# A change to a kernel

A Trainium2 kernel in Tile. Each change is traced through the code before it is run; then its result is given, and at the end why.

## The inputs

From the reference program:

~~~python
D_MODEL = 2048
BATCH = 1
SEQ = 256
DEPTH = 1
RMS_EPS = 1e-6
RWKV_WIDTH = D_MODEL // 2
RWKV_HEAD = 64
RWKV_HEADS = RWKV_WIDTH // RWKV_HEAD
DECAY_RANK = 64
AAA_RANK = 64
GATE_RANK = 160
RWKV_GN_EPS = 64e-5
S5_WIDTH = D_MODEL // 2
S5_GROUP = 16
S5_GROUPS = S5_WIDTH // S5_GROUP
S5_STATE = 64
DT_MIN = 1e-3
DT_MAX = 1e-1
N_GROUPS = 4
EXPERTS_PER_GROUP = 8
N_EXPERTS = N_GROUPS * EXPERTS_PER_GROUP
TOP_K_INNER = 2
D_EXPERT = D_MODEL // 4
RWKV_SPLITS = [RWKV_WIDTH, 2 * RWKV_WIDTH, 3 * RWKV_WIDTH, 3 * RWKV_WIDTH + DECAY_RANK, 3 * RWKV_WIDTH + DECAY_RANK + AAA_RANK]
RWKV_COLS = 3 * RWKV_WIDTH + DECAY_RANK + AAA_RANK + GATE_RANK
IN_SPLITS = [RWKV_COLS, RWKV_COLS + S5_WIDTH, RWKV_COLS + S5_WIDTH + D_MODEL]
IN_COLS = RWKV_COLS + S5_WIDTH + 2 * D_MODEL
kernel_name = "hybrid_rwkv7_s5_hmoe_block"
~~~

The reference program's inputs, by name, type and shape:

~~~text
x: float32 [1, 256, 2048]
norm_mix_g: float32 [1, 2048]
w_in: float32 [1, 2048, 8480]
rwkv_mu: float32 [1, 3360]
rwkv_w0: float32 [1, 1024]
rwkv_w_up: float32 [1, 64, 1024]
rwkv_a0: float32 [1, 1024]
rwkv_a_up: float32 [1, 64, 1024]
rwkv_g_up: float32 [1, 160, 1024]
rwkv_k_k: float32 [1, 1024]
rwkv_k_a: float32 [1, 1024]
rwkv_r_k: float32 [1, 16, 64]
rwkv_ln_w: float32 [1, 1024]
rwkv_ln_b: float32 [1, 1024]
rwkv_w_out: float32 [1, 1024, 2048]
s5_lam_re: float32 [1, 64, 64]
s5_lam_im: float32 [1, 64, 64]
s5_log_step: float32 [1, 64]
s5_b_re: float32 [1, 64, 64, 16]
s5_b_im: float32 [1, 64, 64, 16]
s5_c_re: float32 [1, 64, 16, 64]
s5_c_im: float32 [1, 64, 16, 64]
s5_d: float32 [1, 1024]
s5_w_glu_v: float32 [1, 1024, 2048]
s5_w_glu_g: float32 [1, 1024, 2048]
w_out: float32 [1, 2048, 2048]
norm_ffn_g: float32 [1, 2048]
router_group_w: float32 [1, 2048, 4]
router_group_b: float32 [1, 4]
router_expert_w: float32 [1, 2048, 32]
router_expert_b: float32 [1, 32]
moe_w_gate: float32 [1, 32, 2048, 512]
moe_w_up: float32 [1, 32, 2048, 512]
moe_w_down: float32 [1, 32, 512, 2048]
norm_final_g: float32 [2048]
~~~

## The kernel

This version passes the check below. Parts that the changes do not touch are left out, as marked.

~~~python
import math
from contextlib import ExitStack
import concourse.bass as bass
import concourse.tile as tile
from concourse import mybir
from concourse.masks import make_identity
from concourse._compat import with_exitstack
F32 = mybir.dt.float32
F32R = mybir.dt.float32r
I32 = mybir.dt.int32
AF = mybir.ActivationFunctionType
OP = mybir.AluOpType
AX = mybir.AxisListType
# ... lines 14 to 16 left out
D = 2048
W = 1024
NE = 32
# ... lines 20 to 28 left out
for _n, _w in (("mixg", 16), ("ffng", 16), ("mu", 27), ("w0", 8), ("a0", 8), ("kk", 8), ("ka", 8),
# ... lines 30 to 33 left out
class Timeline:
# ... lines 35 to 38 left out
    def _cells(self, ap):
# ... lines 40 to 42 left out
        ext = sum(st * (k - 1) for st, k in ap.ap[1:])
# ... lines 44 to 52 left out
    def run(self, eng, cost, outs, ins, after=0.0, own=0.0):
# ... lines 54 to 76 left out
class Paced:
    def __init__(self, eng, kind, tl):
        self._e, self._k, self._tl = eng, kind, tl
        self.after = 0.0
    def __getattr__(self, name):
        f = getattr(self._e, name)
        def g(*a, **k):
            aps = [x for x in a if hasattr(x, "tensor")]
            outs = [k[n] for n in ("out", "accum_out") if k.get(n) is not None]
            if not (a and "out" in k):
                outs.append(aps.pop(0)) if "out" not in k else None
            ins = aps + [x for n, x in k.items() if n not in ("out", "accum_out") and hasattr(x, "tensor")]
# ... lines 89 to 104 left out
            else:
                fast = name in ("tensor_scalar", "tensor_copy", "memset")
                c = 0.07 + n * (0.52e-3 if fast else 6.3e-3 if name == "reciprocal" else 1.04e-3)
# ... lines 108 to 112 left out
        return g
_BLOCKS = (["u%d" % j for j in range(8)] + ["lora", "xg"] + [c + str(j) for c in "rkv" for j in range(8)] +
           ["ga%d" % j for j in range(16)] + ["gb%d" % j for j in range(16)])
@with_exitstack
def hybrid_block(ctx: ExitStack, tc: tile.TileContext, x, win, win32, par, lora, gup, sb, sc, wglu, wro, wout,
                 rw, rb, mg, mu_, md, fing, out):
    nc = tc.nc
    ctx.enter_context(tc.manual_schedule())
    cp = ctx.enter_context(tc.tile_pool(name="cp", bufs=1))
    ar = ctx.enter_context(tc.tile_pool(name="ar", bufs=1))
    psA = ctx.enter_context(ExitStack())
    pm = psA.enter_context(tc.tile_pool(name="pm", bufs=1, space=PSUM))
    sf = psA.enter_context(tc.tile_pool(name="sf", bufs=1))
    sw = psA.enter_context(tc.tile_pool(name="sw", bufs=1))
# ... lines 127 to 133 stand in the diff
            DBG(nc, name, ap, shape)
    def slot(name, dtype=F32):
        cnt[0] += 1
        live[0] += 1
        assert live[0] <= NA, name
        dbg("alloc", f"{name}_{cnt[0]}", None)
        return ar.tile([128, 2048], dtype, tag="a", bufs=NA, name=f"{name}_{cnt[0]}")
    def half(name, dtype=F32):
        cnt[0] += 1
        return ar.tile([128, 1024], dtype, tag="b", bufs=NB + 1, name=f"{name}_{cnt[0]}")
    def free(n=1):
        live[0] -= n
    def room(n):
        return live[0] + n <= NA
    def stile(shape, tag, bufs=2, dtype=F32):
        cnt[0] += 1
        return pools[0].tile(shape, dtype, tag=tag, bufs=bufs, name=f"{tag}_{cnt[0]}")
# ... lines 151 to 153 left out
                                                       (nc.gpsimd, "pool")))
    halves = []
    rkv = lambda hf: ["%s%d" % (c, 4 * hf + j) for c in "rkv" for j in range(4)]
    blocks = lambda c, n: ["%s%d" % (c, j) for j in range(n)]
    r0, r1, gb_ = rkv(0), rkv(1), blocks("gb", 16)
    ORDER = (["u0", "u1", "lora"] + r0[:4] + ["u2"] + r0[4:8] + ["u3"] + r0[8:] + ["u4", "xg", "w32", "u5"] +
             gb_[:5] + ["u6"] + gb_[5:10] + ["u7"] + gb_[10:] + r1 + blocks("ga", 16) + blocks("glu", 16) + blocks("ro", 8))
    for n in ORDER:
        if n == "w32":
            halves.append((win32, 512))
            continue
        w = wglu[int(n[3:])] if n[:3] == "glu" else wro[int(n[2:])] if n[:2] == "ro" else win[_BLOCKS.index(n)]
        halves += [(w[:, 0:1024], 1024), (w[:, 1024:2048], 1024)]
    for n in range(4):
# ... lines 168 to 196 stand in the diff
        def __init__(self):
            self.pos = self.nd = self.nh = 0
            self.raw, self.hi, self.lo = {}, {}, {}
            self.there, self.free, self.end = [], [], {}
        def load(self, upto):
            while self.nd < min(upto, len(halves)):
                src, w = halves[self.nd]
                t = half("wr")
                d = t[:, :w] if len(src.shape) == 2 else t.rearrange("p (k c) -> p k c", k=2)
                nc.sync.dma_start(d, src)
                self.raw[self.nd] = t
                clk["dma"] = max(clk["dma"], self.free[self.nd - NB] if self.nd >= NB else 8.0) + 1.5
                self.there.append(clk["dma"] + 2.0)
                self.nd += 1
        def make(self, n, tag):
            w = halves[n][1]
            t = sw.tile([128, 1024], F32R, tag=tag, bufs=NW + 1, name=f"{tag}{n}")
# ... lines 214 to 216 left out
        def next(self):
            i = self.pos
            self.end[i - 1] = clk["pe"]
            while self.nh < min(i + NW + 1, len(halves)):
                n = self.nh
                self.load(n + NB)
                raw = self.raw.pop(n)
                act.after = dve.after = max(self.end.get(n - NW - 1, 0.0), self.there[n])
                t, w = self.make(n, "wh")
                act.copy(t[:, :w], raw[:, :w])
                self.hi[n] = t
                t, w = self.make(n, "wl")
                dve.tensor_tensor(t[:, :w], raw[:, :w], self.hi[n].bitcast(F32)[:, :w], op=OP.subtract)
                act.after = dve.after = 0.0
                self.lo[n] = t
                self.free.append(clk["dve"])
                self.nh += 1
            self.pos += 1
            return self.hi.pop(i), self.lo.pop(i)
    def split(hi, lo, src):
        act.copy(hi, src)
        dve.tensor_tensor(lo, src, hi.bitcast(F32), op=OP.subtract)
    hv = Halves()
    def mm3(ps, w, a, start, stop):
        for i, (x_, y_) in enumerate(((0, 0), (0, 1), (1, 0))):
            pe.matmul(ps, lhsT=w[x_], rhs=a[y_], start=start and i == 0, stop=stop and i == 2)
    xt = [slot("x") for _ in range(2)]
    for i in range(2):
        nc.sync.dma_start(xt[i], x[i * 128:(i + 1) * 128, :])
    hv.load(NB - 1)
    prm = cp.tile([128, NPC], F32, name="prm")
# ... lines 248 to 250 left out
    ident = cp.tile([128, 128], F32, name="ident")
    make_identity(nc, ident)
    jp = half("jp")[:, :128]
    pool.iota(jp, pattern=[[1, 128]], base=0, channel_multiplier=-1, allow_small_or_imprecise_dtypes=True)
    iot = cp.tile([128, T], F32, name="iot")
    pool.iota(iot, pattern=[[1, T]], base=0, channel_multiplier=0, allow_small_or_imprecise_dtypes=True)
    mask = cp.tile([128, 2, 128], F32, name="mask")
    dve.tensor_scalar(mask[:, 0], jp, 0.0, None, op0=OP.is_gt)
    dve.tensor_scalar(mask[:, 1], jp, 0.0, None, op0=OP.is_ge)
    bones = cp.tile([128, 128], F32, name="bones")
# ... lines 261 to 263 left out
    bmean = cp.tile([128, 128], F32, name="bmean")
    dve.tensor_scalar(bmean, bones, 1.0 / 64, None, op0=OP.mult)
    hsel = cp.tile([128, 4, 8], F32, name="hsel")
# ... lines 267 to 270 left out
    hsel_t = cp.tile([8, 4, 128], F32, name="hsel_t")
    cst = cp.tile([128, 8], F32, name="cst")
    for i, v in enumerate((RMS_EPS, GN_EPS, MAGIC, math.pi / 2, 1.0)):
        dve.memset(cst[:, i:i + 1], v)
    c_rms, c_gn, c_magic, c_hpi = (cst[:, i:i + 1] for i in range(4))
    dvd = cp.tile([128, 64], F32, name="dvd")
    om_mu = dvd[:, 0:27]
    dve.tensor_scalar(om_mu, P("mu", 0, 27), -1.0, 1.0, op0=OP.mult, op1=OP.add)
    om_ka = dvd[:, 32:40]
    dve.tensor_scalar(om_ka, P("ka", 0, 8), -1.0, 1.0, op0=OP.mult, op1=OP.add)
    def pmm():
        cnt[0] += 1
        return pm.tile([128, 512], F32, tag="mm", bufs=2, name=f"mm_{cnt[0]}")
    def ps5():
        cnt[0] += 1
        return pm.tile([128, 512], F32, tag="s5", bufs=3, name=f"s5_{cnt[0]}")
    def psd():
        cnt[0] += 1
        return pm.tile([128, 512], F32, tag="sd", bufs=3, name=f"sd_{cnt[0]}")
    hT = [[slot("hT", F32R) for _ in range(2)] for _ in range(2)]
    def hk(k):
        return [t[k // 8][:, (k % 8) * 256:(k % 8 + 1) * 256] for t in hT]
    ps = psd()
    for b in range(4):
        pe.transpose(ps[:8, b * 128:(b + 1) * 128], hsel[:, b], ident)
    dve.tensor_copy(hsel_t.rearrange("p a b -> p (a b)"), ps[:8])
    def rstd(ss, eps_ap, scale):
        r = stile([128, 1], "rs", 4)
        act.activation(r, ss, AF.Sqrt, bias=eps_ap, scale=scale)
        dve.reciprocal(r, r)
        return r
    xs, rr = [], []
    for i in range(2):
        sq = slot("sq")
        ss = stile([128, 1], "ss", 4)
        act.activation(sq, xt[i], AF.Square, accum_out=ss)
        xs.append(sq)
        rr.append(ss)
    for i in range(2):
        r = rstd(rr[i], c_rms, 1.0 / D)
        for g in range(4):
            cs = slice(g * 512, (g + 1) * 512)
            dve.tensor_scalar(xs[i][:, cs], xt[i][:, cs], r, None, op0=OP.mult)
    hr = slot("hr")
    for g in range(4):
        for i in range(2):
            ps = psd()
            for j in range(4):
                pe.transpose(ps[:, j * 128:(j + 1) * 128], xs[i][:, (4 * g + j) * 128:(4 * g + j + 1) * 128], ident)
# ... lines 320 to 325 left out
            split(hi, lo, w_)
    del xt, xs, hr
    free(5)
    done = set()
    def proj(ncol=128):
        ps = pmm()
        if ncol == 32:
            w = hv.next()
# ... lines 334 to 339 left out
        yield from block([hk(k) for k in range(16)], ps)
# ... lines 341 to 346 left out
    def block(acts, ps):
        n = len(acts)
        for k in range(n):
            if k % 8 == 0:
                w = hv.next()
# ... lines 352 to 356 left out
    def s5():
        Cc = slot("Cc")
        nc.gpsimd.dma_start(Cc, sc)
        c = {n: stile([128, 32], "c5" + n, 1) for n in
             ("step", "re", "th", "rho", "fh", "fl", "f", "t0", "t1", "t2", "cs", "sn", "kr", "ki")}
# ... lines 362 to 368 left out
        dve.tensor_scalar(n_, c["th"], 1.0 / TWO_PI, MAGIC, op0=OP.mult, op1=OP.add)
        dve.tensor_scalar(n_, n_, MAGIC, None, op0=OP.subtract)
        P1, P2, P3 = 6.28125, 0.0019350051879882812, 3.0199159819567e-07
        r_ = c["t1"]
        dve.scalar_tensor_tensor(r_, n_, -P1, c["th"], op0=OP.mult, op1=OP.add)
        dve.scalar_tensor_tensor(r_, n_, -P2, r_, op0=OP.mult, op1=OP.add)
        dve.scalar_tensor_tensor(r_, n_, -P3, r_, op0=OP.mult, op1=OP.add)
# ... lines 376 to 379 left out
        act.activation(c["cs"], c["t2"], AF.Sin, bias=c_hpi, scale=-1.0)
        dve.tensor_mul(c["cs"], c["cs"], c["rho"])
        dve.tensor_scalar(c["cs"], c["cs"], 1.0, None, op0=OP.subtract)
# ... lines 383 to 386 left out
        dve.reciprocal(c["t0"], c["t0"])
        yield 0
        dve.tensor_mul(c["kr"], c["cs"], lre)
# ... lines 390 to 393 left out
        dve.tensor_mul(c["t2"], c["cs"], lim)
        dve.tensor_sub(c["ki"], c["ki"], c["t2"])
        dve.tensor_mul(c["ki"], c["ki"], c["t0"])
        dve.tensor_scalar(c["f"], r_, 1.0 / TWO_PI, None, op0=OP.mult)
        dve.tensor_scalar(c["fh"], c["f"], MAGIC / 65536, None, op0=OP.add)
        dve.tensor_scalar(c["fh"], c["fh"], MAGIC / 65536, None, op0=OP.subtract)
# ... lines 400 to 402 left out
        CR, tmp = slot("CR"), slot("ctmp")
# ... lines 404 to 418 left out
        dve.scalar_tensor_tensor(CINv, CINv, -1.0, tv, op0=OP.mult, op1=OP.subtract)
        free(2)
        yield 0
        ring, vring = slot("ring"), slot("vring")
# ... lines 423 to 427 left out
        def tables(q):
            E = ring[:, q % 3 * 512:q % 3 * 512 + 512].rearrange("p (a t) -> p a t", a=2)
            act.activation(E[:, 0], iot, AF.Copy, scale=c["fh"][:, q:q + 1])
            act.activation(E[:, 1], iot, AF.Identity, scale=c["f"][:, q:q + 1], bias=c_magic)
            yield E
            dve.scalar_tensor_tensor(E[:, 0], E[:, 1], MAGIC, E[:, 0], op0=OP.subtract, op1=OP.subtract)
            dve.scalar_tensor_tensor(E[:, 0], iot, c["fl"][:, q:q + 1], E[:, 0], op0=OP.mult, op1=OP.subtract)
            yield
            act.activation(E[:, 1], E[:, 0], AF.Identity, bias=c_magic)
# ... lines 437 to 478 left out
        prods, yps = {}, {}
# ... lines 480 to 524 left out
    def rwkv(hf):
# ... lines 526 to 563 left out
            dve.scalar_tensor_tensor(blk(k1, b), blk(k_, b), col("kk", b), pw[:, T:], op0=OP.mult, op1=OP.mult)
# ... lines 565 to 580 left out
        act.activation(PP, IP, AF.Exp, scale=-C0)
        yield 0
        act.activation(IP, IP, AF.Exp, scale=C0)
        sfac = stile([128, 4], "sfac")
        act.activation(sfac, fac, AF.Exp, scale=-C0)
        act.activation(mid, mid, AF.Exp, scale=C0)
        yield 0
        for b in B4:
            act.activation(blk(k2, b), blk(a_, b), AF.Identity, scale=col("ka", b),
                           bias=om_ka[:, 4 * hf + b:4 * hf + b + 1])
# ... lines 591 to 613 left out
        for i, (src, c) in enumerate(((v_, 0), (v_, 1), (BK[:, :1024], 0), (BK[:, 1024:], 0))):
# ... lines 615 to 636 left out
        def scores(dst, c, which, mk):
            pss = [psd(), psd()]
            for x, (b, ki, a) in enumerate(which):
                for hp in range(2):
                    pr = slice(64 * hp, 64 * hp + 64)
# ... lines 642 to 651 left out
        def upto(dst, c):
# ... lines 653 to 662 left out
        for bb in range(4):
            pr = slice(32 * bb, 32 * bb + 32)
# ... lines 665 to 692 left out
        for c in range(2):
# ... lines 694 to 697 left out
            R = slot("R")
            yield from upto(R, c)
            if c:
                free()
# ... lines 702 to 704 left out
            for h in range(8):
                pe.matmul(Gp[:, 64 * h:64 * h + 64], lhsT=KA[:, (h % 2 * 4 + h // 2) * 128:(h % 2 * 4 + h // 2 + 1) * 128], rhs=VT[c][:, 64 * h:64 * h + 64],
                          start=(h == 0), stop=False, skip_group_check=True)
            if c:
                for b in B4:
                    pe.matmul(Gp[:, 128 * b:128 * b + 128], lhsT=ar4[:, 2 * b + c, 0], rhs=Sb[:, b],
                              start=False, stop=False, skip_group_check=True)
            pool.memset(U, 0.0)
            Up = psd()
            for bb in range(4):
                pr = slice(32 * bb, 32 * bb + 32)
                act.copy(Gs[pr], Gp[pr])
                yield Gs[pr]
                for h in range(8):
                    pe.matmul(Up[pr, 64 * h:64 * h + 64], lhsT=TL[pr, m_of(h)], rhs=Gs[pr, 64 * h:64 * h + 64],
                              start=(h == 0), stop=True, skip_group_check=True)
                act.copy(U[pr], Up[pr])
                yield U[pr]
                if bb < 3:
                    pn = slice(32 * bb + 32, 32 * bb + 64)
                    for h in range(8):
                        pe.matmul(Gp[pn, 64 * h:64 * h + 64], lhsT=mat(AB, h)[:, pn],
                                  rhs=U[:, 64 * h:64 * h + 64], start=False, stop=True, skip_group_check=True)
            if c == 0:
                Sp = psd()
                for h in range(8):
                    o = Sp[64 * (h % 2):64 * (h % 2) + 64, 64 * (h // 2):64 * (h // 2) + 64]
                    hs = slice(64 * h, 64 * h + 64)
                    pe.matmul(o, lhsT=BT[:, hs], rhs=U[:, hs], start=True, stop=False)
                    pe.matmul(o, lhsT=KT[:, hs], rhs=VT[0][:, hs], start=False, stop=True)
                for hp in range(2):
                    pr = slice(64 * hp, 64 * hp + 64)
                    dve.tensor_mul(Sb[pr, :, pr], Sp[pr, 0:256].rearrange("p (b i) -> p b i", b=4),
                                   sfac[pr, :, None].to_broadcast([64, 4, 64]))
            yp = psd()
            for b in B4:
                yo = yp[:, 128 * b:128 * b + 128]
                for hp in range(2):
                    h = 2 * b + hp
                    hs = slice(64 * h, 64 * h + 64)
                    o = yo[64 * hp:64 * hp + 64]
                    pe.matmul(o, lhsT=U[:, hs], rhs=rv(h, 0), start=True, stop=False, skip_group_check=True)
                    pe.matmul(o, lhsT=VT[c][:, hs], rhs=rv(h, 1), start=False, stop=not c,
                              skip_group_check=True)
                if c:
                    pe.matmul(yo, lhsT=Sb[:, b], rhs=ar4[:, 2 * b + c, 1], start=False, stop=True,
                              skip_group_check=True)
            act.copy(YY.rearrange("p (b c t) -> p b c t", b=4, c=2)[:, :, c],
                     yp.rearrange("p (b t) -> p b t", b=4))
            free()
        yield YY
        free(4)
        dbg("y%d" % hf, YY, [128, 1024])
        if hf == 0:
            St["yf"] = slot("Yf")
        q1 = slot("gn")[:, :1024]
        gut = slot("gu")
# ... lines 762 to 764 left out
        for i in range(2):
            hs = slice(512 * i, 512 * i + 512)
# ... lines 767 to 769 left out
            act.activation(q1[:, hs], YY[:, hs], AF.Square)
# ... lines 771 to 775 left out
        nrm = stile([8, T], "nrm", 1)
        act.activation(nrm, pn[:8, :T], AF.Sqrt, bias=c_gn[:8], scale=1.0 / 64)
        dve.reciprocal(nrm, nrm)
        yield nrm, gu1
        for b in B4:
# ... lines 781 to 786 left out
            act.activation(blk(YY, b), blk(YY, b), AF.Identity, scale=col("lnw", b), bias=col("lnb", b))
# ... lines 788 to 792 left out
        free(3)
        done.add(("y", hf))
# ... lines 795 to 797 left out
    def shift(dst, ps, mcol, M=128):
        mu = P("mu", mcol)[:M]
        act.activation(dst, ps[:M, :T], AF.Copy, scale=om_mu[:M, mcol:mcol + 1])
        dve.scalar_tensor_tensor(dst[:, 1:], ps[:M, :T - 1], mu, dst[:, 1:], op0=OP.mult, op1=OP.add)
# ... lines 802 to 804 left out
    def front():
        St["u"] = slot("u")
# ... lines 807 to 809 left out
        LORA = {"lora": ("lw", 24, AF.Tanh, 128, 64), "xg": ("xg1", 25, AF.Sigmoid, 128, 128),
                "w32": ("xg2", 26, AF.Sigmoid, 32, 32)}
        def put(n, ps):
# ... lines 813 to 816 left out
            elif n[0] == "u":
                j = int(n[1:])
                act.copy(St["u"][:, j * T:(j + 1) * T], ps[:, :T])
            elif n[0] == "g":
                i, j = "ab".index(n[1]), int(n[2:])
                act.copy(sgj(i, j), ps[:, :T])
# ... lines 823 to 825 left out
                if j % 8 == 7 and i == 1:
                    nc.sync.dma_start(sgd[j // 8], sg[i][j // 8])
                    free()
            else:
                ti, (hf, b) = "rkv".index(n[0]), divmod(int(n[1:]), 4)
                t, o = ((St["rk", hf], 0), (St["rk", hf], 1024), (St["vb", hf], 0))[ti]
                shift(t[:, o + b * T:o + (b + 1) * T], ps, 8 * ti + 4 * hf + b)
            done.add(n)
# ... lines 834 to 837 left out
        def glu():
            flush()
            while "z" not in done or not room(2):
                yield "drain"
            z = (slot("zh", F32R), slot("zl", F32R))
            for i in range(2):
                hs = slice(i * 1024, (i + 1) * 1024)
                split(z[0][:, hs], z[1][:, hs], St["u"][:, hs])
            free()
            for h in range(2):
                sg[1][h] = slot("sg")
                nc.sync.dma_start(sg[1][h], sgd[h])
            zk = [[t[:, k * T:(k + 1) * T] for t in z] for k in range(8)]
            def put(j, pv, pg):
                tg = stile([128, T], "tg")
# ... lines 853 to 855 left out
            for j in range(16):
# ... lines 857 to 860 left out
                late.append(lambda a=(j, pv, pg): put(*a))
                yield
            free(2)
        for n in ORDER:
# ... lines 865 to 867 left out
            if need:
                flush()
                while not room(len(need)):
                    yield "drain"
            for p_ in need:
                if p_ == "sg":
                    sg["ab".index(n[1])][int(n[2:]) // 8] = slot("sg")
                else:
                    St[p_] = slot(p_[0])
            ps = yield from proj(32 if n == "w32" else 128)
            late.append(lambda n=n, ps=ps: put(n, ps))
            yield
        flush()
        free(4)
        yield from glu()
        flush()
        while ("y", 1) not in done:
            yield "drain"
        Y = (slot("Yh", F32R), slot("Yl", F32R))
        for i in range(2):
            hs = slice(i * 1024, (i + 1) * 1024)
            split(Y[0][:, hs], Y[1][:, hs], St["yf"][:, hs])
        free()
        mh = [[slot("mix", F32R) for _ in range(2)] for _ in range(2)]
        St["mix"] = lambda k: [t[k // 8][:, (k % 8) * T:(k % 8 + 1) * T] for t in mh]
        yk = [[t[:, k * T:(k + 1) * T] for t in Y] for k in range(8)]
        def put_mix(j, ps):
            tg = stile([128, T], "tg")
            dve.tensor_mul(tg, sgj(0, j), ps[:, :T])
            dve.tensor_add(tg, tg, sgj(1, j))
            late.append(lambda: split(*St["mix"](j), tg))
        for j in range(16):
            if j % 2:
                xw.issue(min(xw.n + 1, PRE))
            ps = pmm() if j % 2 else ps5()
            for _ in block(yk, ps):
                pass
            late.append(lambda j=j, ps=ps: put_mix(j, ps))
        flush()
        flush()
        free(6)
    class Side:
        def __init__(self, gen):
            self.gen, self.ready, self.alive, self.eng = gen, 0.0, True, "pe"
        def advance(self):
            try:
                d = next(self.gen)
# ... lines 915 to 927 left out
    s5_side = Side(s5())
    sides = [Side(heads()), s5_side]
    stuck = 0
    for tok in front():
        now = clk["pe"]
        sides.sort(key=lambda s_: (s_ is s5_side) != (St.get("q", 0) < 32 * (now - Z0) / (Z1 - Z0)))
        if tok == "drain":
            stuck = 0 if any(s_.can(now) and s_.advance() for s_ in sides) else stuck + 1
            clk["pe"] += 0.2 * (stuck > 0)
            assert stuck < 200, (live[0], sorted(map(str, done)))
            continue
        while any(s_.can(clk["pe"]) and clk["pe"] < now + SIDE and clk["dve"] <= clk["pe"] + LEAD and
                  clk["act"] <= clk["pe"] + LEAD and s_.advance() for s_ in sides):
# ... lines 941 to 949 stand in the diff
    nc.gpsimd.dma_start(rwt, rw)
    rbt = cp.tile([128, 36], F32, name="rbt")
    nc.gpsimd.dma_start(rbt, rb.to_broadcast([128, 36]))
    dve.tensor_mul(rwt, rwt, P("ffng", 0, 16)[:, :, None].to_broadcast([128, 16, 36]))
    ssp = cp.tile([128, 2, 4], F32, name="ssp")
    pl = psd()
    def after(n, pss):
# ... lines 957 to 970 stand in the diff
        yield
        for i in range(2):
            for j in range(4):
                pe.matmul(pl[:, i * 36:(i + 1) * 36], lhsT=xT[i][:, j * 128:(j + 1) * 128], rhs=rwt[:, 4 * n + j],
                          start=(n == 0 and i == 0 and j == 0), stop=(n == 3 and j == 3), skip_group_check=True)
# ... lines 976 to 982 stand in the diff
        for kh in range(8):
            w = hv.next()
            next(prev, None)
            if kh % 3 == 2:
                xw.issue(xw.n + 1)
            for i in range(2):
                for kk in range(2):
                    k = 2 * kh + kk
                    a = [t[:, i * 128:(i + 1) * 128] for t in mix(k)]
                    wk = [t[:, kk * 512:(kk + 1) * 512] for t in w]
                    for x_, y_ in ((0, 0), (0, 1), (1, 0)):
                        pe.matmul(pss[i], lhsT=a[x_], rhs=wk[y_], start=(k == 0 and x_ + y_ == 0),
                                  stop=(k == 15 and x_ == 1))
# ... lines 996 to 1003 stand in the diff
    act.activation(rr, rr, AF.Sqrt, bias=c_rms, scale=1.0 / D)
    dve.reciprocal(rr, rr)
    lg = cp.tile([128, 2, 36], F32, name="lg")
    for i in range(2):
        dve.scalar_tensor_tensor(lg[:, i], pl[:, i * 36:(i + 1) * 36], rr[:, i], rbt, op0=OP.mult, op1=OP.add)
    next(prev, None)
    free()
    psA.close()
    St.clear()
    del mix
    psB = ctx.enter_context(ExitStack())
    pq = psB.enter_context(tc.tile_pool(name="pq", bufs=1, space=PSUM))
    pools[0] = psB.enter_context(tc.tile_pool(name="sB", bufs=1))
# ... lines 1017 to 1022 stand in the diff
    pool.memset(onesm, 1.0)
    R = lambda n, w: stile([128, 2] + list(w), "ro_" + n, 1)
    bc = lambda ap, *w: ap.to_broadcast([128, 2] + list(w))
    def first_max(src, w, nm):
        m = R(nm + "m", [1])
        dve.tensor_reduce(m, src, axis=AX.X, op=OP.max)
        eq = R(nm + "e", [w])
        dve.tensor_tensor(eq, src, bc(m, w), op=OP.is_lt)
        dve.scalar_tensor_tensor(eq, eq, 100.0, bc(iot[:, None, 0:w], w), op0=OP.mult, op1=OP.add)
        ix = R(nm + "i", [1])
        dve.tensor_reduce(ix, eq, axis=AX.X, op=OP.min)
        oh = R(nm + "o", [w])
        dve.tensor_tensor(oh, bc(iot[:, None, 0:w], w), bc(ix, w), op=OP.is_equal)
# ... lines 1036 to 1046 left out
    dve.tensor_reduce(sel, selp.rearrange("p i g e -> p i e g"), axis=AX.X, op=OP.add)
    m1, oh1 = first_max(sel, 8, "a")
    sel2 = R("sel2", [8])
    dve.scalar_tensor_tensor(sel2, oh1, -1e30, sel, op0=OP.mult, op1=OP.add)
# ... lines 1051 to 1058 left out
    pp = pst("tr", 2)
    pe.matmul(pp[:, 0:32], lhsT=mask[:, 0], rhs=asg[:, 0], start=True, stop=True)
    pe.matmul(pp[:, 32:64], lhsT=onesm, rhs=asg[:, 0], start=True, stop=False)
    pe.matmul(pp[:, 32:64], lhsT=mask[:, 0], rhs=asg[:, 1], start=False, stop=True)
    pos = R("pos", [32])
    dve.scalar_tensor_tensor(pos, pp[:, 0:64].rearrange("p (i e) -> p i e", i=2), 1.0, asg, op0=OP.add, op1=OP.mult)
    dve.tensor_scalar(pos, pos, 1.0, None, op0=OP.subtract)
    dbg("pos", pos, [128, 64])
    gts = R("gts", [32])
    gtr = R("gtr", [32, 2])
    ovd = dr.tile([NE, 128, 2], F32, name="ovd")
    def weights():
        gs = R("gs", [1])
        dve.tensor_reduce(gs, ge, axis=AX.X, op=OP.add)
        gp = R("gp", [1])
        dve.reciprocal(gp, gs)
        w1 = R("w1", [1])
        dve.tensor_scalar(w1, e2, 1.0, None, op0=OP.add)
        dve.reciprocal(w1, w1)
# ... lines 1078 to 1084 left out
        dbg("gts", gts, [128, 64])
# ... lines 1086 to 1088 left out
        dve.scalar_tensor_tensor(ovf, pos, float(CAP), gts, op0=OP.is_ge, op1=OP.mult)
        ov1 = R("ov1", [32])
        dve.tensor_scalar(ov1, pos, float(CAP), None, op0=OP.is_ge)
        ov2 = stile([128, 1], "ov2", 1)
        dve.tensor_reduce(ov2, ov1, axis=AX.XY, op=OP.max)
        pool.dma_start(ovd.rearrange("e p i -> p i e"), ovf)
        return ov2
    G4 = {}
    def gather(b):
        while not room(2):
            yield
        xw.spare = 0
        xg = [slot("xg") for _ in range(2)]
        oh = [stile([128, 4, CAP], "oh%d" % i, 2, F32R) for i in range(2)]
        ogT = half("ogT", F32R).rearrange("p (e t) -> p e t", e=4)
        gs = stile([128, 4, 2], "gs")
        for i in range(2):
            pb = pos[:, i, 4 * b:4 * b + 4][:, :, None].to_broadcast([128, 4, CAP])
            dve.tensor_tensor(oh[i], iot[:, None, 0:CAP].to_broadcast([128, 4, CAP]), pb, op=OP.is_equal)
        G4[b] = (xg, ogT, gs)
        yield
        for d2 in range(8):
            ps = pst("tr", 2)
            for dd in range(2):
                d = 2 * d2 + dd
                for i in range(2):
                    for x_ in range(2):
                        pe.matmul(ps[:, dd * 256:(dd + 1) * 256], lhsT=xn[i][x_][:, d * 128:(d + 1) * 128],
                                  rhs=oh[i].rearrange("p a b -> p (a b)"), start=(i + x_ == 0), stop=(i + x_ == 2))
            for dd in range(2):
                d = 2 * d2 + dd
                act.activation(xg[d // 8][:, (d % 8) * 256:(d % 8 + 1) * 256], ps[:, dd * 256:(dd + 1) * 256],
                               AF.Copy, scale=P("ffng", d))
            yield
        ps = pst("tr", 2)
        for e in range(4):
            for hh in range(2):
                for i in range(2):
                    pe.matmul(ps[64 * hh:64 * hh + 64, 2 * e:2 * e + 2], lhsT=oh[i].bitcast(F32)[:, e],
                              rhs=gtr[:, i, 4 * b + e], start=(i == 0 and e == 0), stop=(i == 1),
                              skip_group_check=True)
        dve.tensor_copy(gs.rearrange("p e x -> p (e x)"), ps[:, 0:8])
        yield
        for e in range(4):
            ps = pst("tr", 2)
            for i in range(2):
                pe.transpose(ps[:CAP, i * 128:(i + 1) * 128], oh[i].bitcast(F32)[:, e], ident)
# ... lines 1136 to 1173 stand in the diff
        if e == 10:
            pov = pst("tr", 2)
            pe.matmul(pov[:, 0:1], lhsT=onesm, rhs=ov2, start=True, stop=True)
            ovn = stile([128, 1], "ovn", 1)
            dve.tensor_scalar(ovn, pov[:, 0:1], 0.0, float(NE), op0=OP.is_gt, op1=OP.mult)
            ovi = stile([128, 1], "ovi", 1, I32)
            dve.tensor_copy(ovi, ovn)
            nov = nc.values_load(ovi[0:1, 0:1], min_val=0, max_val=NE)
        if e == NE - 3:
# ... lines 1183 to 1256 stand in the diff
        for i in range(2):
            dve.tensor_scalar(dg[:, i], ident, rr[:, i], None, op0=OP.mult)
        for d in range(16):
            ps = pst("tr", 2)
            for i in range(2):
                for x_ in range(2):
                    pe.matmul(ps[:, i * 128:(i + 1) * 128], lhsT=xn[i][x_].bitcast(F32)[:, d * 128:(d + 1) * 128],
                              rhs=dg[:, i], start=(x_ == 0), stop=(x_ == 1))
            act.activation(h2[d // 8][:, (d % 8) * 256:(d % 8 + 1) * 256], ps[:, :256], AF.Copy, scale=P("ffng", d))
        free(4)
    with tc.For_i(0, nov, 1) as ev:
        gt = stile([128, 2], "ogt", 1)
# ... lines 1269 to 1275 stand in the diff
                nc.sync.dma_start(wt.rearrange("p (k c) -> p k c", k=16),
                                  src[bass.ds(ev, 1)].rearrange("e (k p) c -> p (e k) c", p=128)[:, :, f * 128:(f + 1) * 128])
                for k in range(16):
                    pe.matmul(pgu[:, ti * 256:(ti + 1) * 256], lhsT=wt[:, k * 128:(k + 1) * 128],
                              rhs=h2[k // 8][:, (k % 8) * 256:(k % 8 + 1) * 256], start=(k == 0), stop=(k == 15))
            hf_ = hid[:, f * 256:(f + 1) * 256]
            act.activation(hf_, pgu[:, 0:256], AF.Silu)
            dve.tensor_mul(hf_, hf_, pgu[:, 256:512])
        wd = [slot("owd") for _ in range(4)]
        for f in range(4):
# ... lines 1286 to 1303 stand in the diff
    win = f["w_in"][0].reshape(16, 128, 8480)
    r0, k0, v0, lo, xg, u0, ga, gb = 0, 1024, 2048, 3072, 3200, 3360, 4384, 6432
    starts = [u0 + 128 * j for j in range(8)] + [lo, xg]
    for base, n in ((r0, 8), (k0, 8), (v0, 8), (ga, 16), (gb, 16)):
        starts += [base + 128 * j for j in range(n)]
    W1 = np.empty((66, 128, 16, 128), np.float32)
    for i, s in enumerate(starts):
        W1[i] = win[:, :, s:s + 128].transpose(1, 0, 2)
    w32 = win[:, :, 3328:3360].transpose(1, 0, 2).reshape(128, 512)
    col = lambda a: a.reshape(-1, 128).T
    mu = f["rwkv_mu"][0]
    mucols = np.zeros((128, 27), np.float32)
    mucols[:, :26] = mu[:3328].reshape(26, 128).T
    mucols[:32, 26] = mu[3328:]
    stc = lambda a: a.reshape(32, 128).T
    lst = np.repeat(f["s5_log_step"][0][:, None], 64, axis=1)
    par = np.concatenate([col(f["norm_mix_g"][0]), col(f["norm_ffn_g"][0]), mucols,
# ... lines 1321 to 1323 left out
                          stc(f["s5_lam_im"][0]), stc(lst)], axis=1)
    lora = np.concatenate([f["rwkv_w_up"][0], f["rwkv_a_up"][0]], axis=0)
    sb = np.zeros((4, 2, 16, 8, 2, 2, 64), np.float32)
    scm = np.zeros((2, 64, 2, 32, 2, 16), np.float32)
    for a, (bn, cn) in enumerate((("s5_b_re", "s5_c_re"), ("s5_b_im", "s5_c_im"))):
# ... lines 1329 to 1336 left out
    rwm = np.concatenate([f["router_group_w"][0], f["router_expert_w"][0]], axis=1)
    rbm = np.concatenate([f["router_group_b"][0], f["router_expert_b"][0]])[None]
    return dict(x=f["x"][0], win=W1.reshape(66, 128, 2048), win32=w32, par=par, lora=lora, gup=f["rwkv_g_up"][0],
                sb=sb.reshape(128, 2048), sc=scm.reshape(128, 2048), wglu=wglu, wro=wro, wout=f["w_out"][0],
                rw=rwm.reshape(16, 128, 36).transpose(1, 0, 2), rb=rbm, mg=f["moe_w_gate"][0], mu_=f["moe_w_up"][0],
                md=f["moe_w_down"][0], fing=f["norm_final_g"][None])
_OUTS = [((T, D), "float32")]
def kernel(**inputs):
# ... lines 1345 to 1360 left out
    return r.results[0]["out_0_dram"].reshape(1, T, D)
~~~

## The check

Each version is built for the chip and then run in the instruction-level simulator with its race detector on. The run must end, and the outputs must be finite and agree with the reference within bounds. A version can fail by a data race, a semaphore race, a deadlock, NaN or inf, wrong values, a read of memory that it has not written, or a refusal by the build. The simulator fills memory that was never written with NaN and refuses most reads of bytes that still belong to an earlier tile. Tile gives a tile its slot at its first write; tiles of one tag take their slots in the order in which the code first writes them, while other ready work may be reordered; a deadlock over slots is found when the kernel is built.

## Change 1, to the kernel above

~~~diff
--- before.py
+++ after.py
@@ -127,7 +127,7 @@
     pools = [sf]
     dr = ctx.enter_context(tc.tile_pool(name="dr", bufs=1, space=DRAM))
     cnt = [0]
-    NA, NB, NW = 18, 4, 2
+    NA, NB, NW, NX = 18, 4, 2, 2
     live = [0]
     def dbg(name, ap, shape):
         if DBG is not None:
@@ -168,29 +168,39 @@
         for kh in range(8):
             halves.append((wout[kh * 256:(kh + 1) * 256, n * 512:(n + 1) * 512].rearrange("(k p) c -> p k c", p=128), 1024))
     etiles = []
-    for e in range(NE):
-        for kg in range(4):
-            for src in (mg, mu_):
-                etiles.append((4, src[e, kg * 512:(kg + 1) * 512, :].rearrange("(k p) c -> p k c", p=128)))
-        for kg in range(4):
-            etiles.append((1, md[e, kg * 128:(kg + 1) * 128, :]))
+    for e in range(NE + 1):
+        if e < NE:
+            for kg in range(4):
+                for src in (mg, mu_):
+                    etiles.append(src[e, kg * 512:(kg + 1) * 512, :])
+        if e:
+            etiles += [md[e - 1, :, t * 512:(t + 1) * 512] for t in range(4)]
     class Experts:
         def __init__(self):
-            self.n = self.pos = self.spare = 0
-            self.t = {}
+            self.n = self.pos = self.spare = self.more = 0
+            self.t, self.used = {}, []
         def issue(self, upto=10 ** 6, spare=0):
-            while self.n < min(upto, len(etiles)) and room(1 + spare):
-                t = slot("wt")
-                k, src = etiles[self.n]
-                nc.sync.dma_start(t.rearrange("p (k c) -> p k c", k=k) if k > 1 else t, src)
-                self.t[self.n] = t
+            while self.n < min(upto, len(etiles)) and (self.more or room(1 + spare)):
+                x_ = self.more > 0
+                if x_:
+                    self.more -= 1
+                    t = pools[0].tile([128, 2048], F32, tag="wx", bufs=NX, name=f"wx{self.n}")
+                else:
+                    t = slot("wt")
+                nc.sync.dma_start(t.rearrange("p (k c) -> p k c", k=4),
+                                  etiles[self.n].rearrange("(k p) c -> p k c", p=128))
+                self.t[self.n] = (t, x_)
                 self.n += 1
         def next(self):
             self.issue(self.pos + 1)
             self.pos += 1
-            return self.t.pop(self.pos - 1)
-        def done(self, n):
-            free(n)
+            t, x_ = self.t.pop(self.pos - 1)
+            self.used.append(x_)
+            return t
+        def done(self):
+            self.more += sum(self.used)
+            free(len(self.used) - sum(self.used))
+            self.used = []
             self.issue(spare=self.spare)
     xw = Experts()
     class Halves:
@@ -941,9 +951,11 @@
             pass
     dbg("front", clk, None)
     mix = St["mix"]
-    acc = [slot("acc") for _ in range(2)]
-    for i in range(2):
-        nc.gpsimd.dma_start(acc[i], x[i * 128:(i + 1) * 128, :])
+    acc = [slot("acc").rearrange("p (i c) -> p i c", i=2) for _ in range(2)]
+    for h in range(2):
+        nc.gpsimd.dma_start(acc[h], x.rearrange("(i p) c -> p i c", i=2)[:, :, h * 1024:(h + 1) * 1024])
+    def A(i, c, w=512):
+        return acc[c // 1024][:, i, c % 1024:c % 1024 + w]
     xn = [[slot("xn", F32R) for _ in range(2)] for _ in range(2)]
     rt = slot("rt")
     rwt = rt[:, :576].rearrange("p (k e) -> p k e", k=16)
@@ -957,14 +969,14 @@
         xT = [rt[:, 576 + 512 * i:1088 + 512 * i] for i in range(2)]
         pts = [None, None]
         for i in range(2):
-            a = acc[i][:, n * 512:(n + 1) * 512]
+            a = A(i, n * 512)
             dve.tensor_add(a, a, pss[i])
             act.activation(xT[i], a, AF.Square, accum_out=ssp[:, i, n:n + 1])
         yield
         for i in range(2):
             pts[i] = psd()
             for j in range(4):
-                pe.transpose(pts[i][:, j * 128:(j + 1) * 128], acc[i][:, n * 512 + j * 128:n * 512 + (j + 1) * 128], ident)
+                pe.transpose(pts[i][:, j * 128:(j + 1) * 128], A(i, n * 512 + j * 128, 128), ident)
         yield
         for i in range(2):
             act.copy(xT[i], pts[i])
@@ -976,7 +988,7 @@
         yield
         for i in range(2):
             cs = slice(n * 512, (n + 1) * 512)
-            split(xn[i][0][:, cs], xn[i][1][:, cs], acc[i][:, cs])
+            split(xn[i][0][:, cs], xn[i][1][:, cs], A(i, n * 512))
     prev = iter(())
     for n in range(4):
         pss = [pmm(), pmm()] if n % 2 else [ps5(), ps5()]
@@ -996,8 +1008,6 @@
         prev = after(n, pss)
     for _ in range(4):
         next(prev)
-    for i in range(2):
-        dbg("x2_%d" % i, acc[i], [128, 2048])
     free(4)
     rr = cp.tile([128, 2, 1], F32, name="rr")
     dve.tensor_reduce(rr, ssp, axis=AX.X, op=OP.add)
@@ -1017,6 +1027,7 @@
     def pst(tag, bufs, shape=(128, 512)):
         cnt[0] += 1
         return pq.tile(list(shape), F32, tag=tag, bufs=bufs, name=f"{tag}_{cnt[0]}")
+    xw.more = NX
     xw.issue(spare=2)
     dbg("lg", lg, [128, 72])
     onesm = stile([128, 128], "onesm", 1, F32)
@@ -1136,38 +1147,68 @@
             for hh in range(2):
                 act.copy(ogT[64 * hh:64 * hh + 64, e], ps[:CAP, :T])
             yield
-    def scatter(e, ys):
+    ssf = cp.tile([128, 2, 4], F32, name="ssf")
+    fin = {}
+    def finish(t):
+        for i in range(2):
+            a = A(i, t * 512)
+            act.activation(fin["sq"][:, i * 512:(i + 1) * 512], a, AF.Square, accum_out=ssf[:, i, t:t + 1])
+            dve.tensor_mul(fin["o"][i][:, t * 512:(t + 1) * 512], a, fin["g"][:, t * 512:(t + 1) * 512])
+    def store():
+        r = stile([128, 2, 1], "rl")
+        dve.tensor_reduce(r, ssf, axis=AX.X, op=OP.add)
+        act.activation(r, r, AF.Sqrt, bias=c_rms, scale=1.0 / D)
+        dve.reciprocal(r, r)
+        for h in range(2):
+            for i in range(2):
+                o = fin["o"][i][:, h * 1024:(h + 1) * 1024]
+                if i:
+                    act.activation(o, o, AF.Copy, scale=r[:, i])
+                else:
+                    dve.tensor_scalar(o, o, r[:, i], None, op0=OP.mult)
+                nc.sync.dma_start(out[i * 128:(i + 1) * 128, h * 1024:(h + 1) * 1024], o)
+    def scatter(e, t, ys):
         ogT = G4[e // 4][1]
+        ps = [pst("sc", 3) for _ in range(2)]
         for i in range(2):
-            for hh in range(2):
-                pr = slice(64 * hh, 64 * hh + 64)
-                for n in range(2):
-                    ps = pst("sc", 2)
-                    for x_ in range(2):
-                        pe.matmul(ps, lhsT=ogT[pr, e % 4, i * 128:(i + 1) * 128],
-                                  rhs=ys[x_][pr, n * 512:(n + 1) * 512], start=(x_ == 0), stop=(x_ == 1))
-                    a = acc[i][:, hh * 1024 + n * 512:hh * 1024 + (n + 1) * 512]
-                    dve.tensor_add(a, a, ps)
-                    yield
-    ssf = cp.tile([128, 2, 4], F32, name="ssf")
-    def last_norm():
-        for i in range(2):
-            r = stile([128, 1], "ss", 4)
-            dve.tensor_reduce(r, ssf[:, i], axis=AX.X, op=OP.add)
-            act.activation(r, r, AF.Sqrt, bias=c_rms, scale=1.0 / D)
-            dve.reciprocal(r, r)
-            o = slot("o")
-            for c0, c1 in ((0, 1024), (1024, 2048)) if i == 0 else ((0, 1024), (1024, 1536), (1536, 2048)):
-                dve.scalar_tensor_tensor(o[:, c0:c1], acc[i][:, c0:c1], r, fg[:, c0:c1], op0=OP.mult, op1=OP.mult)
-                nc.sync.dma_start(out[i * 128:(i + 1) * 128, c0:c1], o[:, c0:c1])
-        free(2)
-    def square(i, c):
-        act.activation(o512[:, (4 * i + c) % 2], acc[i][:, c * 512:(c + 1) * 512], AF.Square, accum_out=ssf[:, i, c:c + 1])
+            for x_ in range(2):
+                for hh in range(2):
+                    pr = slice(64 * hh, 64 * hh + 64)
+                    pe.matmul(ps[hh][:, i * 256:(i + 1) * 256], lhsT=ogT[pr, e % 4, i * 128:(i + 1) * 128],
+                              rhs=ys[pr, x_ * 256:(x_ + 1) * 256], start=(x_ == 0), stop=(x_ == 1))
+        for hh in range(2):
+            c = t % 2 * 512 + hh * 256
+            a = acc[t // 2][:, :, c:c + 256]
+            dve.tensor_add(a, a, ps[hh].rearrange("p (i c) -> p i c", i=2))
+        if e == NE - 1:
+            finish(t)
+    def down(e, hT_):
+        g = G4[e // 4][2][:, e % 4, 0:1]
+        for t in range(4):
+            wd = xw.next()
+            yp = pst("y", 2)
+            for k in range(4):
+                lt = hT_[:, (k % 2) * 128 + (k // 2) * 64:(k % 2) * 128 + (k // 2) * 64 + 64]
+                for hh in range(2):
+                    pe.matmul(yp[64 * hh:64 * hh + 64, 0:256], lhsT=lt,
+                              rhs=wd[:, k * 512 + hh * 256:k * 512 + (hh + 1) * 256],
+                              start=(k == 0), stop=(k == 3), skip_group_check=True)
+            xw.done()
+            ys = half("ys", F32R)
+            act.activation(ys[:, 0:256], yp[:, 0:256], AF.Copy, scale=g)
+            dve.scalar_tensor_tensor(ys[:, 256:512], yp[:, 0:256], g, ys.bitcast(F32)[:, 0:256], op0=OP.mult,
+                                     op1=OP.subtract)
+            back()
+            todo.append((e, t, ys))
+    todo = []
+    def back():
+        while todo:
+            scatter(*todo.pop())
     gq = gather(0)
-    sq_ = iter(())
     next(gq)
     ov2 = weights()
-    for e in range(NE):
+    hd_, hT_ = None, None
+    for e in range(NE + 1):
         if e % 4 == 1 and e // 4 + 1 < NE // 4:
             xw.spare = 2
             gq = gather(e // 4 + 1)
@@ -1183,74 +1224,56 @@
             xw.spare = 1
         if e == NE - 2:
             xw.spare = 0
-            fg, f1 = slot("fg"), half("f1")
-            f2 = half("f2")
-            nc.gpsimd.dma_start(f1[0:1], fing[:, 0:1024])
-            nc.gpsimd.dma_start(f2[0:1], fing[:, 1024:2048])
+            fin["g"], f1 = slot("fg"), half("f1")
+            for h in range(2):
+                nc.gpsimd.dma_start(f1[32 * h:32 * h + 1], fing[:, h * 1024:(h + 1) * 1024])
         if e == NE - 1:
             for n in range(4):
-                ps = pst("tr", 2)
-                pe.matmul(ps, lhsT=onesm[0:1], rhs=(f1, f2)[n // 2][0:1, n % 2 * 512:(n % 2 + 1) * 512], start=True, stop=True)
-                act.copy(fg[:, n * 512:(n + 1) * 512], ps)
-        xw.issue(spare=xw.spare)
-        xg, _, gs = G4[e // 4]
-        lh = lambda k: xg[k // 8][:, (k % 8) * 256 + (e % 4) * 64:(k % 8) * 256 + (e % 4) * 64 + 64]
-        gu = pst("gu", 2)
-        for kg in range(4):
-            if e == 0:
-                next(gq)
-                next(gq)
-            wg_, wu_ = xw.next(), xw.next()
-            for kk in range(4):
-                k = 4 * kg + kk
-                for ti, wt in enumerate((wg_, wu_)):
-                    for hh in range(2):
-                        pe.matmul(gu[64 * hh:64 * hh + 64, ti * 256:(ti + 1) * 256], lhsT=lh(k),
-                                  rhs=wt[:, kk * 512 + hh * 256:kk * 512 + (hh + 1) * 256],
-                                  start=(k == 0 and ti == 0), stop=(k == 15), skip_group_check=True)
-                if kk % 2:
-                    next(sq_, None)
-                    if e:
+                ps, h = pst("tr", 2), 32 * (n // 2)
+                pe.matmul(ps, lhsT=onesm[h:h + 1], rhs=f1[h:h + 1, n % 2 * 512:(n % 2 + 1) * 512], start=True, stop=True)
+                act.copy(fin["g"][:, n * 512:(n + 1) * 512], ps)
+        if e < NE:
+            xg, _, gs = G4[e // 4]
+            lh = lambda k: xg[k // 8][:, (k % 8) * 256 + (e % 4) * 64:(k % 8) * 256 + (e % 4) * 64 + 64]
+            gu = pst("gu", 1)
+            for kg in range(4):
+                if e == 0:
+                    next(gq)
+                    next(gq)
+                wg_, wu_ = xw.next(), xw.next()
+                for kk in range(4):
+                    k = 4 * kg + kk
+                    for ti, wt in enumerate((wg_, wu_)):
+                        for hh in range(2):
+                            pe.matmul(gu[64 * hh:64 * hh + 64, ti * 256:(ti + 1) * 256], lhsT=lh(k),
+                                      rhs=wt[:, kk * 512 + hh * 256:kk * 512 + (hh + 1) * 256],
+                                      start=(k == 0 and ti == 0), stop=(k == 15), skip_group_check=True)
+                    if kk % 2 and e:
                         next(gq, None)
-            xw.done(2)
-        for _ in sq_:
-            pass
-        if e % 4 in (0, 3):
-            for _ in gq:
-                pass
-        if e % 4 == 3:
-            free(2)
-        hd = stile([128, 256], "hd")
-        r = gs[:, e % 4, 1:2]
-        act.activation(hd, gu[:, 0:256], AF.Silu, scale=r)
-        dve.scalar_tensor_tensor(hd, gu[:, 256:512], r, hd, op0=OP.mult, op1=OP.mult)
-        hps = pst("tr", 2)
-        for j in range(2):
-            pe.transpose(hps[:, j * 128:(j + 1) * 128], hd[:, j * 128:(j + 1) * 128], ident)
-        hT_ = stile([128, 256], "hT_")
-        act.copy(hT_, hps[:, 0:256])
-        yps = [pst("y", 2) for _ in range(2)]
-        for kg in range(4):
-            wd = xw.next()
-            lt = hT_[:, (kg % 2) * 128 + (kg // 2) * 64:(kg % 2) * 128 + (kg // 2) * 64 + 64]
-            for n in range(2):
-                for hh in range(2):
-                    pe.matmul(yps[n][64 * hh:64 * hh + 64], lhsT=lt,
-                              rhs=wd[:, hh * 1024 + n * 512:hh * 1024 + (n + 1) * 512],
-                              start=(kg == 0), stop=(kg == 3), skip_group_check=True)
-            xw.done(1)
-        ys = [half("ys", F32R) for _ in range(2)]
-        g = gs[:, e % 4, 0:1]
-        for n in range(2):
-            cs = slice(n * 512, (n + 1) * 512)
-            act.activation(ys[0][:, cs], yps[n], AF.Copy, scale=g)
-            dve.scalar_tensor_tensor(ys[1][:, cs], yps[n], g, ys[0].bitcast(F32)[:, cs], op0=OP.mult, op1=OP.subtract)
-        sq_ = scatter(e, ys)
-    act.activation(ovn, c_rms, AF.Sqrt)
-    o512 = half("o512").rearrange("p (a b) -> p a b", a=2)
-    for n, _ in enumerate(sq_):
-        square(n // 4, n % 4)
-    last_norm()
+                xw.done()
+                back()
+            if e % 4 in (0, 3):
+                for _ in gq:
+                    pass
+            if e % 4 == 3:
+                free(2)
+            hd = stile([128, 256], "hd")
+            r = gs[:, e % 4, 1:2]
+            act.activation(hd, gu[:, 0:256], AF.Silu, scale=r)
+            dve.scalar_tensor_tensor(hd, gu[:, 256:512], r, hd, op0=OP.mult, op1=OP.mult)
+        else:
+            act.activation(ovn, c_rms, AF.Sqrt)
+            fin["sq"], fin["o"] = half("sq"), [slot("o") for _ in range(2)]
+        if e:
+            down(e - 1, hT_)
+        if e < NE:
+            hps = pst("tr", 2)
+            for j in range(2):
+                pe.transpose(hps[:, j * 128:(j + 1) * 128], hd[:, j * 128:(j + 1) * 128], ident)
+            hT_ = stile([128, 256], "hT_")
+            act.copy(hT_, hps[:, 0:256])
+    back()
+    store()
     with tc.If(nov > 0):
         h2 = [slot("h2") for _ in range(2)]
         dg = stile([128, 2, 128], "dg", 1)
@@ -1269,7 +1292,7 @@
         nc.sync.dma_start(gt, ovd[bass.ds(ev, 1)].rearrange("e p i -> p (e i)"))
         hid = slot("ohid")
         for f in range(4):
-            pgu = pst("gu", 2)
+            pgu = pst("gu", 1)
             for ti, src in enumerate((mg, mu_)):
                 wt = slot("owt")
                 free()
@@ -1286,18 +1309,17 @@
             nc.sync.dma_start(wd[f], md[bass.ds(ev, 1)].rearrange("e (f p) c -> p (e f) c", p=128)[:, f, :])
         for i in range(2):
             for n in range(4):
-                ps = pst("sc", 2)
+                ps = pst("sc", 3)
                 for f in range(4):
                     pe.matmul(ps, lhsT=hid[:, f * 256 + i * 128:f * 256 + i * 128 + 128],
                               rhs=wd[f][:, n * 512:(n + 1) * 512], start=(f == 0), stop=(f == 3))
-                a = acc[i][:, n * 512:(n + 1) * 512]
+                a = A(i, n * 512)
                 dve.scalar_tensor_tensor(a, ps, gt[:, i:i + 1], a, op0=OP.mult, op1=OP.add)
         free(5)
     with tc.If(nov > 0):
-        for i in range(2):
-            for c in range(4):
-                square(i, c)
-        last_norm()
+        for t in range(4):
+            finish(t)
+        store()
 def _lay_out(inputs):
     import numpy as np
     f = {k: np.asarray(v) for k, v in inputs.items()}
~~~

### Trace

1. The hunks in order.
 - NX=2 is added.
 - `etiles` is reordered, and `md` is now cut by columns.
 - `Experts` gains `more`, `used` and tag "wx" (2 × 8 KiB, pool sB).
 - `acc` becomes two column halves [128, 2, 1024], reached through `A(i, c, w)`.
 - `after()` goes through `A`.
 - The x2 debug taps are removed.
 - `xw.more = NX` is set after `pools[0]` becomes sB.
 - `finish`, `store`, `down`, `back` and `todo` are new, and `scatter` is rewritten. The expert loop runs to NE+1 with the down-projection one expert late.
 - PSUM tags: gu goes 2→1 and sc 2→3.
 - `f1` now holds both gain rows, at partitions 0 and 32.
 - The overflow loop and the last If use `A`, `finish` and `store`.

2. PSUM: the tags in pq are tr 2, gu 1, sc 3, y 2, which is 8 banks. The overflow loop repeats "gu" with 1 and "sc" with 3. It fits exactly.

3. Tile order: does the consumption order match `etiles`? e=0 lists gates(0). e=1 lists gates(1), then four tiles of md[0]. e=32 lists only md[31]. The loop takes eight gate tiles for e<NE and then `down(e-1)` takes four. At e=0 `if e:` skips down. The orders are equal.

4. Shapes: `md[e-1, :, t*512:(t+1)*512]` is [512, 512]. With "(k p) c -> p k c", p=128, it becomes [128, 4, 512], which is the view of the 2048-wide tile. A gate tile is also [512, 512]. The contiguous runs are 2 KiB.

5. Is a tile ever popped before it is issued? `next` calls `issue(self.pos+1)`, which needs `more` or `room(1)`. After psA the live slots are acc 2 and xn 4, plus 2 to 4 xg, out of 18. At least 8 are left for weights, plus 2 wx. `done` returns each kind by its flag: with used=[True, False], more gains 1 and free(1) runs. At most two gate tiles are held. It cannot run dry.

6. Can `for _ in gq: pass` spin for ever on `while not room(2)`? At e=1 spare is 2. With 18 live, a `done` on two wt tiles gives 16, `room(3)` is false, and the next `next(gq)` sees `room(2)` and takes xg. If the pair used was wx, only wx is refilled and a later pair frees the slots. The gate and down `done` calls pass through more than ten tiles by e=3, so room appears. After that, 14 or so steps against 8 per expert finish by the drain at e%4==3.

7. fg at e=30: spare=1 is set at e=29. From 18 live, a pair freed gives 16, `room(2)` allows one, and 17 stay. A wx refill does not count in `live`. fg makes 18, so the assert holds. At e=32: acc 2, xn 4, fg 1, at most 4 wt, o 2, which is 13. In the overflow: 9 + h2 2, minus xn 4, + ohid 1, + owd 4, which is 12.

8. Tag "b", five slots: can the delayed scatter starve it? At e=5 `gather(2)` starts while (3, 3) is still in `todo`, so ogT0 is held. `back()` after the first gate pair runs that scatter. ogT2 is first written only after eight d2 steps, later than that. Live at worst are two ogT and two ys, then f1 or sq in place of an ogT. `half("f1")` at e=30 sits beside ogT7 and ys, and f1 is last read at e=31. At most five. Slots are drawn from a free set, since ogT outlives many ys allocations here.

9. `gs`, bufs 2: `down(3)` at e=4 reads G4[0][2]. `gather(2)` writes the third gs in e=5 or later. `down` indexes G4 with its own e, not the loop's, so e-1=3 reads block 0. Closed.

10. `hd` and `hT_`: at trip e, `down(e-1, hT_)` runs before `hT_` is rebound, and `hd` of e is transposed after that. Both have two buffers. The single gu bank at e+1 waits for the Silu and multiply of e. Both were issued before `down(e-1)` on ACT and DVE and wait only for work issued earlier, the gate matmuls on PE among it. No cycle.

11. Down algebra: `hd` holds hidden hh*256+c on partitions 64*hh. Transposed block j at column j*128+64*hh holds hidden hh*256+j*128+p. For k=3 the slice is 128+64=192, hence j=1, hh=1, hidden 384+p. That matches rows k*128+p of md. `yp` rows 64*hh get columns t*512+hh*256. Two `start` matmuls hit one bank in different quadrants. The Trainium skill's PSUM page makes the clear per bank × written quadrant, so neither clears the other.

12. Scatter: does a second `start` clear a sum in progress? In `ps[hh]`, i=0 runs x_=0, 1 to its end before i=1 starts at columns 256:512. The earlier data stays. Do row tiles collide? hh=0 reads rows 0–63 and hh=1 rows 64–127. That page forbids different row tiles in one bank at once, but `ps[0]` and `ps[1]` are separate banks. Reuse of a bank by the other row tile (3 buffers, 2 per call) waits for the DVE add that read it. Legal.

13. Scatter targets: column t*512+hh*256 lies in `acc[t//2]` at t%2*512+hh*256. For t=3, hh=1 this is acc[1] at 768:1024, in bounds. The in-place add takes a [128, 2, 256] PSUM view with one PSUM input. `ys` columns 0:512 are written by ACT and DVE before `back()` hands them over, and columns above 512 are never read.

14. The last scatters: does `finish` run before all sums are in? (30, 3) stays in `todo` after e=31. `back()` in `down(31)` at t=0 runs it before (31, 0) is appended. The final `back()` runs (31, 3). `finish(t)` follows the last add to columns t. `fin["g"]` exists from e=31, and `fin["sq"]` and `fin["o"]` are set before `down(31)`. `store` follows four finishes, so ssf and o are fully written.

15. Gain: rows at partitions 0 and 32 are written by two DMAs. Matmuls read `onesm[32:33]` and `f1[32:33]`, a legal row start, and n=2 reads channels 1024:1536. `ovn` is written at e=10 and only rewritten for the table. `r` is [128, 2, 1], as `rr` is, and `r[:, i]` is [128, 1].

16. The second pass under `If`: `finish` rewrites o after the first output DMA reads it, and `store` rewrites `out`. Tile tracks both overlaps through the same tiles and DRAM tensor. With overflow, acc was added through `A(i, n*512)`, which matches its width.

17. Space: tags "a" 144 KiB and "b" 20 KiB, cp near 8, the printed sB tags about 13 and wx 16, near 201 of about 208 KiB. Some tiles are not printed, so the total cannot be closed exactly. Before sB, sw alone took 24 KiB in the same place.

18. No fault was found. The riskiest new access is the delayed scatter's read of the old block's ogT, closed by `back()` after the first gate pair and by the tile's release after its last read. What remains open is unprinted space in sB. The forecast is that the version passes.

Verdict before the run: it passes the check (chance of passing: 83 in 100).

### Result

The version deadlocked.

~~~text
DeadlockException: Deadlock detected!
Tile owt_1805_16339 (needed by I-16323, BassTileLoopBlock from kernel.py::1290) is waiting for a slot of tag 'a' of pool 'ar' (bufs=18); only 7 of that tag's slots are held (by acc_591_8131, acc_592_8132, fg_1702_15693, h2_1783_16222, h2_1784_16223, o_1762_16083, o_1763_16084), but this control-flow block can't start until as many are free as its body uses.
If the tiles on a line above must be live at the same time, raise bufs= for their tag or give some of them another tag.
  line 1380, in kernel: with _tile.TileContext(nc) as tc:
~~~

## Trying a fix

The message says that the overflow loop, whose `owt` lacks a slot, cannot start: 7 of tag 'a''s 18 slots are held, so 11 are free. Printed calls in the body number 13: one `hid`, eight `wt` (four `f`, two sources), four `wd`. `free()` after `wt` lowers only the Python counter; step 7's total of 12 follows that counter. The seven are `acc` 2, `fg` 1, `h2` 2 and `o` 2. The last two are new: `fin["o"]` is made once before the loop, and `finish` and `store` use it again under the last `If`. The old `last_norm` made each `o` in its own pass, leaving 5 held, and 5 + 13 = 18. A repair can end the first pair's life before the loop. Fresh tiles in the last `If` do so and keep the fused finish.

~~~diff
--- before.py
+++ after.py
@@ -1318,4 +1318,5 @@
         free(5)
     with tc.If(nov > 0):
+        fin["o"] = [slot("o") for _ in range(2)]
         for t in range(4):
             finish(t)
~~~

The first `o` pair now ends with the first `store`, so 5 slots stay held and 13 are free, exactly what the loop body takes. The second pair is written in full by four `finish` calls inside its own `If`, after `h2` is released. The Python counter reaches 9 of 18. The margin at the loop is zero, as before change 1. The simulator has not yet run the new numeric path, which is the remaining risk. Chance of passing: 86 in 100.

The patched version passed the check.

The run confirms that the build now orders the whole kernel and that the outputs agree in the simulator; the patched version was not run on a chip. The patch cures the fault for the check and keeps the fused finish. It leaves no spare slot at the loop, and `live` still counts the first `o` pair. Using fewer `owt` tiles in the loop body would be another place to mend.

## Why change 1 failed

The rule that decides the case comes from the message, not from the kernel code: the loop block starts only when as many slots of the tag are free as its body uses. The passing run fits a charge for each `owt` tile, with the block filling the tag exactly. Before the change these lines were protected because each call of `last_norm()` made its own `o`, so no output tile lived across the loop.

On a chip. The build stops while the instructions are being ordered, so no program exists and nothing reaches a chip.

The trace in hindsight. Step 7 went wrong. For the overflow it wrote "9 + h2 2, minus xn 4, + ohid 1, + owd 4, which is 12". It assumed without checking that the counter `live` measures what a loop block needs.

By the slots held plus the tiles of the loop body, 5 + 13 = 18, the old code already had nothing to spare at this block, so two more tiles living across the loop were enough to break it.

Step 16 saw that in the second pass "`finish` rewrites o after the first output DMA reads it" and checked only the order of the accesses. The same fact means that both `o` tiles keep their slots through `For_i`, which was not carried back to the sum of step 7. Step 18 then named unprinted sB space as what remains open, while the shortage lay in tag "a".

To carry over. When a change makes a tile live across a control-flow block of Tile such as `For_i` that does not use it, or adds tiles of the same tag to the body of such a block, add the slots held at its start to every tile of that tag created in its body, unrolled Python trips included, and compare with `bufs`. A Python counter such as `live` does not give that sum.
